# A change to a kernel

A Trainium2 kernel in Tile for eight cores. Each change is traced through the code before it is run; then its result is given, and at the end why.

## The inputs

From the reference program:

~~~python
D_MODEL = 2048
BATCH = 1
SEQ = 512
DEPTH = 1
N_MIXERS = 2
N_HEADS = 16
HEAD_DIM = 128
N_KV_GROUPS = 4
HEADS_PER_GROUP = N_HEADS // N_KV_GROUPS
CMP_BLOCK = 32
CMP_STRIDE = 16
CMP_HIDDEN = 2 * HEAD_DIM
SEL_BLOCK = 64
SEL_TOPK = 16
WINDOW = 512
Q_BLOCK = 128
N_GATES = 3
KV_WIDTH = N_KV_GROUPS * HEAD_DIM
NSA_IN_COLS = N_HEADS * HEAD_DIM + 6 * KV_WIDTH + N_GATES * N_HEADS
REL_BUCKETS = 32
REL_MAX_DIST = 128
SSM_GROUP = 16
SSM_GROUPS = D_MODEL // SSM_GROUP
SSM_STATE = 64
D_FF = ((8 * D_MODEL + 2) // 3 + 255) // 256 * 256
N_NSA_LAYERS = (DEPTH + N_MIXERS - 1) // N_MIXERS
N_S5_LAYERS = DEPTH // N_MIXERS
RMS_EPS = 1e-6
NEG_INF = -1e30
FORCE_SCORE = 1e9
kernel_name = "nsa_s5_interleaved_hybrid"
~~~

The reference program's inputs, by name, type and shape, before any split over the cores:

~~~text
x: bfloat16 [1, 512, 2048]
rel_bias: bfloat16 [32, 16]
mix_norm_g: bfloat16 [1, 2048]
ffn_norm_g: bfloat16 [1, 2048]
final_norm_g: bfloat16 [2048]
nsa_w_in: bfloat16 [1, 2048, 5168]
nsa_w_out: bfloat16 [1, 2048, 2048]
cmp_pos_k: bfloat16 [1, 32, 128]
cmp_w1_k: bfloat16 [1, 4096, 256]
cmp_w2_k: bfloat16 [1, 256, 128]
cmp_pos_v: bfloat16 [1, 32, 128]
cmp_w1_v: bfloat16 [1, 4096, 256]
cmp_w2_v: bfloat16 [1, 256, 128]
s5_A_re: bfloat16 [0, 128, 64]
s5_A_im: bfloat16 [0, 128, 64]
s5_log_dt: bfloat16 [0, 128]
s5_B_re: bfloat16 [0, 128, 64, 16]
s5_B_im: bfloat16 [0, 128, 64, 16]
s5_C_re: bfloat16 [0, 128, 16, 64]
s5_C_im: bfloat16 [0, 128, 16, 64]
s5_D: bfloat16 [0, 2048]
s5_w_glu: bfloat16 [0, 2048, 4096]
ffn_w_in: bfloat16 [1, 2048, 11264]
ffn_w_out: bfloat16 [1, 5632, 2048]
~~~

## The kernel

This version passes the check below.

~~~python
import math
import numpy as np
from concourse import mybir
import concourse.bass as bass
BF = mybir.dt.bfloat16
FH = mybir.dt.float16
F32 = mybir.dt.float32
I32 = mybir.dt.int32
AF = mybir.ActivationFunctionType
ALU = mybir.AluOpType
AX = mybir.AxisListType
ET = mybir.EngineType
D = 2048
EPS = 1e-6
NEG = -1e30
SCALE = 128.0 ** -0.5
GROUPS = [list(range(8))]
HB = ((2, 3), (0, 1))
CH = ((0, 4), (4, 6), (6, 8))
KB = 1024
EXP_SET = "natural_log_exp_and_others"
def input_shard_spec():
    all8 = ("core_a", "core_b", "hbm")
    return {
        "rel_bias": (None, all8),
        "nsa_w_out": (None, None, all8),
        "ffn_w_out": (None, None, all8),
        "ffn_norm_g": (None, all8),
        "final_norm_g": (all8,),
    }
def bucket_onehot():
    t = np.zeros((33, 1024), np.float32)
    for k in range(1024):
        dist = 511 - k
        if dist < 0:
            t[32, k] = NEG
            continue
        if dist < 16:
            b = dist
        else:
            v = np.float32(np.log(np.float32(dist) / np.float32(16))) / np.float32(math.log(8.0)) * np.float32(16)
            b = min(16 + int(v), 31)
        t[b, k] = 1.0
    return t
class Bump:
    def __init__(self, pool, base):
        self.pool, self.at, self.rings = pool, base, {}
    def take(self, shape, dt, bufs=1):
        n = int(np.prod(shape[1:])) * mybir.dt.size(dt)
        n = (n + 31) // 32 * 32
        off = self.at
        self.at += n * bufs
        return off
    def tile(self, shape, dt, name):
        return self.pool.tile(shape, dt, name=name, offset=self.take(shape, dt))
    def ring(self, shape, dt, name, bufs):
        off = self.take(shape, dt, bufs)
        return lambda: self.pool.tile(shape, dt, name=name, tag=name, bufs=bufs, offset=off)
def kernel(tc, ins, outs):
    nc = tc.nc
    with tc.sbuf_pool(name="sb", bufs=1) as S, tc.tile_pool(name="ps", bufs=1, space=bass.MemoryType.PSUM) as PS, \
            tc.tile_pool(name="dr", bufs=1, space=bass.MemoryType.DRAM) as DR:
        with tc.manual_schedule(engines={ET.PE, ET.Activation, ET.DVE, ET.Pool, ET.SP}):
            body(tc, nc, ins, outs[0], S, PS, DR)
def body(tc, nc, ins, out, S, PS, DR):
    V_, T_, A_, G_ = nc.vector, nc.tensor, nc.scalar, nc.gpsimd
    nc.scalar.preload_act_table_set(EXP_SET)
    pid = nc.partition_id()
    grp = pid // 2
    par = pid % 2
    oth = 1 - par
    x = ins["x"][0]
    w_in = ins["nsa_w_in"][0].rearrange("(k p) n -> p k n", p=128)
    f_in = ins["ffn_w_in"][0].rearrange("(k p) n -> p k n", p=128)
    f_out = ins["ffn_w_out"][0]
    def mm_ps():
        return PS.tile([128, 512], F32, name="mm", tag="mm", bufs=3)
    def pt_ps():
        return PS.tile([128, 512], F32, name="pt", tag="pt", bufs=2)
    def o_ps():
        return PS.tile([128, 512], F32, name="ops", tag="ops", bufs=2)
    def sm_ps():
        return PS.tile([128, 512], F32, name="sm", tag="sm", bufs=1)
    P = Bump(S, 0)
    wo = P.tile([128, 16, 256], BF, "wo")
    wf = P.tile([128, 16, 1408], BF, "wf")
    xc = P.tile([128, 4, 256], BF, "xc")
    idf = P.tile([128, 128], F32, "idf")
    idb = P.tile([128, 128], BF, "idb")
    idh = P.tile([128, 128], FH, "idh")
    pairm = P.tile([128, 128], F32, "pairm")
    onesf = P.tile([128, 128], F32, "onesf")
    onesb = P.tile([128, 1], BF, "onesb")
    epst = P.tile([128, 1], F32, "epst")
    g2f = P.tile([128, 2], F32, "g2f")
    g3 = P.tile([128, 256], BF, "g3")
    cpay = P.tile([128, 160], FH, "cpay")
    cg = P.tile([128, 8, 160], FH, "cg")
    opay = [P.tile([128, 2, 256], FH, f"opay{h}") for h in range(2)]
    hpay = [P.tile([128, 258], F32, f"hpay{h}") for h in range(2)]
    hb = [P.tile([128, 2, 256], BF, f"hb{h}") for h in range(2)]
    R2 = [P.tile([128, 256], F32, f"R2{h}") for h in range(2)]
    hq = [P.tile([128, 512], BF, f"hq{h}") for h in range(2)]
    hpb = [t[:].bitcast(BF) for t in hpay]
    B0 = P.at
    B = Bump(S, B0)
    xg = [B.tile([128, 8, 2 * (b - a), 64], FH, f"xg{q}") for q, (a, b) in enumerate(CH)]
    wq = B.tile([128, 16, 256], BF, "wq")
    wc = B.tile([128, 16, 128], BF, "wc")
    wk = B.tile([128, 16, 128], BF, "wk")
    wv = B.tile([128, 16, 128], BF, "wv")
    w1 = B.tile([128, 32, 256], BF, "w1")
    kg = B.tile([128, 8, 512], FH, "kg")
    vg = B.tile([128, 8, 512], FH, "vg")
    xT = [B.tile([128, 2 * (b - a), 512], FH, f"xT{q}") for q, (a, b) in enumerate(CH)]
    E0 = max(B0 + int(82.5 * KB), B.at)
    E = Bump(S, E0)
    strip = E.tile([128, 2, 896], F32, "strip")
    qT = E.tile([128, 2, 512], FH, "qT")
    kcp = [E.tile([128, 32, 16], FH, f"kcp{a}") for a in range(2)]
    w2 = E.tile([128, 2, 128], BF, "w2")
    pos = E.tile([32, 128], BF, "pos")
    posT = E.tile([128, 32], F32, "posT")
    wgc = E.tile([128, 16, 6], BF, "wgc")
    kown = E.tile([128, 512], FH, "kown")
    vown = E.tile([128, 4, 128], FH, "vown")
    koth = E.tile([128, 512], FH, "koth")
    voth = E.tile([128, 4, 128], FH, "voth")
    gt = E.tile([128, 4, 6], F32, "gt")
    rsum = [E.tile([128, 2, 4], F32, f"rsum{b}") for b in range(2)]
    rinv = [E.tile([128, 2, 4], F32, f"rinv{b}") for b in range(2)]
    rowm = E.tile([128, 1], F32, "rowm")
    grow2 = E.tile([2, 128], BF, "grow2")
    E1 = Bump(S, E.at)
    E2 = Bump(S, E.at)
    xt = E1.tile([128, 1024], BF, "xt")
    xa = [E1.tile([128, 4, 128], F32, f"xa{q}") for q in range(2)]
    drs = E1.tile([64, 64], F32, "drs")
    warm = E1.tile([128, 512], BF, "warm")
    junk = E1.tile([128, 2, 512], BF, "junk")
    xp = [E1.tile([128, 2 * (b - a), 64], FH, f"xp{q}") for q, (a, b) in enumerate(CH)]
    ssq = E1.tile([128, 2], F32, "ssq")
    lnr = E1.tile([128, 1], F32, "lnr")
    rst = E1.tile([128, 1], F32, "rst")
    grow = E1.tile([16, 128], BF, "grow")
    g1T = E1.tile([128, 16], F32, "g1T")
    oh = E1.tile([33, 1024], BF, "oh")
    rb = E1.tile([33, 2], BF, "rb")
    usb = E1.tile([2, 1024], BF, "usb")
    sflip = E1.tile([128, 2, 896], BF, "sflip")
    jb = E1.tile([128, 128], BF, "jb")
    wg = E1.tile([128, 16, 48], BF, "wg")
    ud = DR.tile([2, 1024], BF, name="ud")
    SYNC = mybir.DependencyInfo(mybir.DependencyClass.Sync, mybir.DependencyReason.DATA)
    def load(dst, src, after=None, eng=None, **kw):
        d = (eng or nc.sync).dma_start(out=dst, in_=src, **kw)
        if after is not None:
            tc.add_manual_dep(d.ins, after.ins.name, SYNC, reason="load keeps the DMA engines free for an earlier send")
        return d
    for h, eng in ((0, nc.sync), (1, nc.scalar)):
        load(xt[h * 64:(h + 1) * 64, :], x[bass.ds(pid * 64, 64), h * 1024:(h + 1) * 1024], eng=eng)
    load(rb[0:32, :], ins["rel_bias"][:, :], eng=nc.scalar)
    load(wk[:], w_in[:, :, bass.ds(grp * 128 + par * 1024 + 3072, 128)], eng=nc.scalar)
    for nm, cond in (("k", par == 0), ("v", par == 1)):
        load(pos[:], ins["cmp_pos_" + nm][0], cond=cond)
    wqs = w_in[:, :, bass.ds(pid * 256, 256)]
    load(wq[:, 0:4], wqs[:, 0:4], eng=nc.scalar)
    ohd = nc.inline_tensor(bucket_onehot(), name="bucket_onehot")
    load(grow[:], ins["mix_norm_g"][0].rearrange("(k p) -> k p", p=128), eng=nc.gpsimd)
    V_.memset(warm[:], 0.0)
    ps = o_ps()
    for n in range(6):
        T_.matmul(ps[:], lhsT=warm[:, 0:128], rhs=warm[:], start=True, stop=True)
    G_.memset(onesf[:], 1.0)
    G_.dma_start(out=oh[:], in_=ohd[:, :])
    V_.memset(rb[32:33, :], 1.0)
    V_.memset(epst[:], EPS)
    V_.memset(onesb[:], 1.0)
    V_.memset(cpay[:], 0.0)
    G_.affine_select(out=idf[:], in_=onesf[:], compare_op=ALU.is_equal, fill=0.0, base=0, pattern=[[-1, 128]], channel_multiplier=1)
    V_.tensor_copy(idb[:], idf[:])
    V_.tensor_copy(pairm[:], idf[:])
    V_.tensor_tensor(pairm[:, 0:64], pairm[:, 0:64], idf[:, 64:128], op=ALU.add)
    V_.tensor_tensor(pairm[:, 64:128], pairm[:, 64:128], idf[:, 0:64], op=ALU.add)
    V_.tensor_copy(idh[:], idf[:])
    G_.affine_select(out=jb[:], in_=onesf[:], compare_op=ALU.is_equal, fill=0.0, base=-127, pattern=[[1, 128]], channel_multiplier=1)
    G_.affine_select(out=rowm[:], in_=onesf[:, 0:1], compare_op=ALU.is_ge, fill=0.0, base=-31, pattern=[[0, 1]], channel_multiplier=1)
    class Coll:
        def __init__(self, shared, sems):
            self.cm = tc.collective(replica_groups=GROUPS, shared_outs=[t[:] for t in shared], sems=sems)
            self.cc = self.cm.__enter__()
            self.sems = list(self.cc.sems)
        def bcast(self, dst, src, pattern="R p f -> S p R f", sizes=None):
            sem = self.sems.pop(0)
            inc = self.cc.remote_dma_broadcast_einops(dst, src, remote_sem=sem, repeat=pattern, sizes=sizes)
            self.cc.wait_inc(sem, inc, acquire=[dst])
            return self.cc.last_trigger
        def close(self):
            self.cm.__exit__(None, None, None)
    c1 = Coll(xg + [kg, vg, cg], 6)
    A_.activation(junk[:, 0], xt[:, 0:512], AF.Square, accum_out=ssq[:, 0:1])
    V_.tensor_tensor_reduce(out=junk[:, 1], in0=xt[:, 512:1024], in1=xt[:, 512:1024], scale=1.0, scalar=0.0,
                            op0=ALU.mult, op1=ALU.add, accum_out=ssq[:, 1:2])
    gp = sm_ps()[:].bitcast(BF)
    T_.transpose(gp[:, 0:16], grow[:], idb[0:16, 0:16])
    V_.tensor_copy(g1T[:], gp[:, 0:16])
    sp = mm_ps()
    tps = []
    for q in range(2):
        ps = pt_ps()[:].bitcast(BF)[:, 0:512].rearrange("p (m f) -> p m f", m=4)
        tps.append(ps)
        for m in range(4):
            T_.transpose(ps[:, m], xt[:, (4 * q + m) * 128:(4 * q + m + 1) * 128], idb[:])
        if q == 0:
            T_.matmul(sp[:, 0:1], lhsT=pairm[:], rhs=ssq[:, 0:1], start=True, stop=False)
            T_.matmul(sp[:, 0:1], lhsT=pairm[:], rhs=ssq[:, 1:2], start=False, stop=True)
    A_.activation(lnr[:], sp[:, 0:1], AF.Ln, bias=epst[:], scale=1.0 / D)
    A_.activation(rst[:], lnr[:], AF.Exp, scale=-0.5)
    A_.activation(drs[:], idf[0:64, 0:64], AF.Copy, scale=rst[0:64])
    rp = mm_ps()
    T_.matmul(rp[:, 0:64], lhsT=onesf[0:64, :], rhs=drs[:], start=True, stop=True)
    for q in range(2):
        gv = g1T[:].rearrange("p (h m) -> p m h", h=2)[:, 4 * q:4 * q + 4]
        V_.tensor_tensor(xa[q][:].rearrange("p m (h t) -> p m h t", h=2), tps[q].rearrange("p m (h t) -> p m h t", h=2),
                         gv.unsqueeze(3).broadcast_to([128, 4, 2, 64]), op=ALU.mult)
    for q, (a, b) in enumerate(CH):
        txp = V_.tensor_tensor(xp[q][:].rearrange("p (h m) t -> p h m t", h=2),
                               xa[a // 4][:, a % 4:a % 4 + b - a].rearrange("p m (h t) -> p h m t", h=2),
                               rp[:, 0:64].unsqueeze(1).unsqueeze(1).broadcast_to([128, 2, b - a, 64]), op=ALU.mult)
        c1.bcast(xg[q][:], xp[q][:], "R p k t -> S p R k t")
    for i in range(2):
        ups = mm_ps()
        T_.matmul(ups[0:2, :], lhsT=rb[:], rhs=oh[:, i * 512:(i + 1) * 512], start=True, stop=True)
        A_.copy(usb[:, i * 512:(i + 1) * 512], ups[0:2, :])
    A_.dma_start(out=ud[:], in_=usb[:])
    gp = sm_ps()[:].bitcast(BF)
    T_.transpose(gp[:, 0:32], pos[:], idb[0:32, 0:32])
    V_.tensor_copy(posT[:], gp[:, 0:32])
    ps = o_ps()
    for n in range(13):
        T_.matmul(ps[:], lhsT=warm[:, 0:128], rhs=warm[:], start=True, stop=True)
    load(wq[:, 4:8], wqs[:, 4:8], after=txp)
    load(wq[:, 8:16], wqs[:, 8:16])
    load(wg[:], w_in[:, :, 5120:5168])
    uap = ud[:]
    for j in range(2):
        load(sflip[:, j], bass.AP(tensor=uap.tensor, offset=uap.offset + j * 1024, ap=[[1, 128], [1, 896]]))
    ORD = [8 * h + m for a, b in CH for h in range(2) for m in range(a, b)]
    def chunk(k):
        q = [q for q, (a, b) in enumerate(CH) if a <= k % 8 < b][0]
        a, b = CH[q]
        return q, (k // 8) * (b - a) + k % 8 - a
    def X(k):
        q, i = chunk(k)
        return xg[q][:, :, i, :]
    def proj(lhs, ps, fill=None, order=ORD):
        for n, k in enumerate(order):
            T_.matmul(ps[:], lhsT=lhs(k), rhs=X(k), start=n == 0, stop=n == 15)
            if fill and n in fill:
                fill[n]()
    for q in range(len(CH)):
        V_.tensor_copy(xT[q][:].rearrange("p k (r t) -> p k r t", r=8), xg[q][:].rearrange("p r k t -> p k r t"))
    ps = mm_ps()
    proj(lambda k: wk[:, k, :], ps)
    tk = A_.copy(kown[:], ps[:])
    c1.bcast(kg[:], kown[:])
    for n, col in enumerate((pid * 2, pid * 2 + 16 + par * 16, pid * 2 + 32 - par * 16)):
        G_.tensor_copy(wgc[:, :, 2 * n:2 * n + 2], wg[:, :, bass.ds(col, 2)])
    load(wc[:], w_in[:, :, bass.ds(grp * 128 + par * 512 + 2048, 128)], after=tk)
    for nm, cond in (("k", par == 0), ("v", par == 1)):
        load(w1[:], ins["cmp_w1_" + nm][0].rearrange("(l p) n -> p l n", p=128), cond=cond)
        load(w2[:], ins["cmp_w2_" + nm][0].rearrange("(h p) d -> p h d", p=128), cond=cond)
    load(wv[:], w_in[:, :, bass.ds(grp * 128 + par * 1024 + 3584, 128)])
    load(grow2[:], ins["ffn_norm_g"][0].rearrange("(k p) -> k p", p=128))
    load(xc[:], x.rearrange("(t p) d -> p t d", p=128)[:, :, bass.ds(pid * 256, 256)])
    load(wo[:], ins["nsa_w_out"][0].rearrange("(k p) n -> p k n", p=128))
    ps = o_ps()
    proj(lambda k: wq[:, k, 0:128], ps, order=range(16))
    A_.activation(qT[:, 0], ps[:], AF.Copy, scale=SCALE)
    def flip(j):
        for i in range(2):
            fps = pt_ps()
            T_.matmul(fps[:, 0:448], lhsT=jb[:], rhs=sflip[:, j, i * 448:(i + 1) * 448], start=True, stop=True)
            (A_.copy if i else V_.tensor_copy)(strip[:, j, i * 448:(i + 1) * 448], fps[:, 0:448])
    def xtok(k, t):
        q, i = chunk(k)
        return xT[q][:, i, t * 128:(t + 1) * 128]
    flip(0)
    ps = sm_ps()
    for t in range(4):
        for k in range(16):
            T_.matmul(ps[:, 18 - 6 * t:24 - 6 * t], lhsT=xtok(k, t), rhs=wgc[:, k, :], start=k == 0, stop=k == 15)
    V_.tensor_scalar(gt[:].rearrange("p t c -> p (t c)"), ps[:, 0:24], -1.0, 40.0, op0=ALU.mult, op1=ALU.min)
    gates = gt
    def sigmoid_neg(v):
        A_.activation(v, v, AF.Exp)
        A_.activation(v, v, AF.Ln, bias=1.0)
        A_.activation(v, v, AF.Exp, scale=-1.0)
    sigmoid_neg(gt[:])
    V_.tensor_tensor(gt[:, 3, 0:2], gt[:, 3, 0:2], rowm[:].broadcast_to([128, 2]), op=ALU.mult)
    prob_ring = {(j, i, b): E2.take([128, 128 * (i + 1)], FH) for b in range(2) for j in range(2) for i in range(4)}
    s_ring = E2.ring([128, 512], F32, "s", 3)
    nm_ring = E2.ring([128, 1], F32, "nm", 4)
    pT_at = {k: E2.take([128, 128 * (k[1] + 1)], FH) for k in prob_ring}
    dg_ring = E2.ring([128, 128], FH, "dgm", 6)
    hx = E2.tile([128, 2, 31], F32, "hx")
    h2 = E2.tile([128, 2, 31], F32, "h2")
    hgl = E2.tile([128, 2, 31], FH, "hgl")
    kcc = E2.tile([128, 31], FH, "kcc")
    vcc = E2.tile([31, 128], FH, "vcc")
    scs = E2.tile([128, 2, 4, 31], F32, "scs")
    cmx = E2.tile([128, 8], F32, "cmx")
    csum = E2.tile([128, 2, 4], F32, "csum")
    pc = E2.tile([128, 2, 4, 31], F32, "pc")
    pcn = E2.tile([128, 2, 4, 31], FH, "pcn")
    pcT = [E2.tile([31, 2, 256], FH, f"pcT{h}") for h in range(2)]
    kT = [kown, koth]
    VV = [vown, voth]
    prob = {}
    spsum = {}
    def u_S(j, i, b):
        n = 128 * (i + 1)
        ps = spsum[j, i, b] = mm_ps()
        T_.matmul(ps[:, 0:n], lhsT=qT[:, j, i * 128:(i + 1) * 128], rhs=kT[b][:, 0:n], start=True, stop=True)
    def softmax(j, i, b):
        n = 128 * (i + 1)
        ps = spsum[j, i, b]
        s, nm = s_ring(), nm_ring()
        V_.tensor_tensor_reduce(out=s[:, 0:n], in0=ps[:, 0:n], in1=strip[:, j, 384 - 128 * i:512], scale=-1.0,
                                scalar=1e38, op0=ALU.add, op1=ALU.min, accum_out=nm[:])
        p = S.tile([128, n], FH, name=f"p{j}{i}{b}", offset=prob_ring[j, i, b])
        A_.activation(p[:], s[:, 0:n], AF.Exp, bias=nm[:], scale=-1.0, accum_out=rsum[b][:, j, 3 - i:4 - i])
        prob[j, i, b] = p
    def hidden(ht):
        for l in range(32):
            T_.matmul(hps[:, ht, 0:31], lhsT=w1[:, l, ht * 128:(ht + 1) * 128], rhs=kcp[l // 16][:, l // 16:l // 16 + 31, l % 16],
                      start=l == 0, stop=l == 31)
    hps = sm_ps()[:].rearrange("p (a f) -> p a f", a=2)
    chain = []
    def step():
        if chain:
            for f in chain.pop(0):
                f()
    diag, pTs, touched = {}, {}, set()
    def u_diag(j, i, b, eng):
        dg = diag[j, i, b] = dg_ring()
        r = rinv[b][:, j, 3 - i:4 - i]
        V_.reciprocal(r, rsum[b][:, j, 3 - i:4 - i])
        eng.tensor_scalar(dg[:], idh[:], r, gates[:, 3 - i, 2 + 2 * b + j:3 + 2 * b + j], op0=ALU.mult, op1=ALU.mult)
    def u_T(j, i, b):
        pp = pTs[j, i, b] = pt_ps()
        for s in range(i + 1):
            T_.matmul(pp[:, s * 128:(s + 1) * 128], lhsT=prob[j, i, b][:, s * 128:(s + 1) * 128], rhs=diag[j, i, b][:], start=True, stop=True)
    def u_evac(j, i, b, eng):
        pp, n = pTs[j, i, b], 128 * (i + 1)
        pT = pTs[j, i, b] = S.tile([128, n], FH, name=f"pT{j}{i}{b}", offset=pT_at[j, i, b])
        eng(pT[:, 0:n], pp[:, 0:n])
    def u_V(j, i, b):
        h = 1 - i // 2
        at = j * 256 + (i % 2) * 128
        for s in range(i + 1):
            T_.matmul(ops[h][:, at:at + 128], lhsT=VV[b][:, s, :], rhs=pTs[j, i, b][:, s * 128:(s + 1) * 128],
                      start=h not in touched, stop=False, skip_group_check=True)
            touched.add(h)
    tasks = [(j, i, b) for j in range(2) for b in range(2) for i in range(4)]
    evac_eng = []
    dve = act = 0
    for _, i, _ in tasks:
        n = 128 * (i + 1)
        dve += n * 1.05 + 400
        act += n * 0.85 + 300
        if dve + n < act + n:
            evac_eng.append(V_.tensor_copy)
            dve += n * 1.05 + 60
        else:
            evac_eng.append(A_.copy)
            act += n * 0.85 + 50
    def live(t):
        return 0 <= t < 16
    def iteration(t):
        if t == 2:
            V_.tensor_copy(koth[:], kg[:, bass.ds(grp * 2 + oth, 1), :].rearrange("p o f -> p (o f)"))
        for u in range(t, min(t + 3, 16 if t > 6 else 8)):
            if tasks[u] not in spsum:
                u_S(*tasks[u])
        if live(t):
            softmax(*tasks[t])
        if live(t - 2):
            u_diag(*tasks[t - 2], G_ if t - 2 < 13 else V_)
        step()
        step()
        if live(t - 4):
            u_evac(*tasks[t - 4], evac_eng[t - 4])
        step()
        if live(t - 3):
            u_T(*tasks[t - 3])
    def cmp_pay():
        cps = sm_ps()
        for ht in range(2):
            T_.matmul(cps[:, 0:31], lhsT=w2[:, ht, :], rhs=hgl[:, ht, :], start=ht == 0, stop=ht == 1)
        for ht in range(2):
            T_.matmul(cps[0:31, 128:256], lhsT=hgl[:, ht, :], rhs=w2[:, ht, :], start=ht == 0, stop=ht == 1)
        V_.tensor_copy(cpay[:, 0:31], cps[:, 0:31])
        last = V_.tensor_copy(cpay[0:31, 32:160], cps[0:31, 128:256])
        c1.bcast(cg[:], cpay[:])
        load(wf[:, :, 0:256], f_in[:, :, bass.ds(pid * 704, 256)], after=last)
    sa = strip[:]
    sv = scs[:].rearrange("p j i c -> p (j i) c")
    cs_ = []
    def score_mm():
        V_.tensor_copy(kcc[:], cg[:, bass.ds(grp * 2, 1), 0:31].rearrange("p o f -> p (o f)"))
        V_.tensor_copy(vcc[:], cg[0:31, bass.ds(grp * 2 + 1, 1), 32:160].rearrange("p o f -> p (o f)"))
        cs = sm_ps()[:, 0:256].rearrange("p (a f) -> p a f", a=8)
        cs_.append(cs)
        for j in range(2):
            for i in range(4):
                T_.matmul(cs[:, 4 * j + 3 - i, 0:31], lhsT=qT[:, j, i * 128:(i + 1) * 128], rhs=kcc[:], start=True, stop=True)
    def score_add():
        bv = bass.AP(tensor=sa.tensor, offset=sa.offset + 31, ap=[list(sa.ap[0]), [896, 2], [128, 4], [16, 31]])
        V_.tensor_tensor(scs[:], cs_[0][:, :, 0:31].rearrange("p (j i) c -> p j i c", j=2), bv, op=ALU.add)
    cmp_steps = [
        [lambda: V_.tensor_copy(hx[:], hps[:, :, 0:31])],
        [lambda: V_.scalar_tensor_tensor(h2[:], hx[:], 0.044715, hx[:], op0=ALU.mult, op1=ALU.mult),
         lambda: V_.scalar_tensor_tensor(h2[:], h2[:], 1.0, hx[:], op0=ALU.add, op1=ALU.mult)],
        [lambda: V_.tensor_scalar(h2[:], h2[:], -1.5957691216057308, 40.0, op0=ALU.mult, op1=ALU.min)],
        [lambda: A_.activation(h2[:], h2[:], AF.Exp)],
        [lambda: A_.activation(h2[:], h2[:], AF.Ln, bias=1.0)],
        [lambda: A_.activation(h2[:], h2[:], AF.Exp, scale=-1.0)],
        [lambda: V_.tensor_tensor(hgl[:], h2[:], hx[:], op=ALU.mult)],
        [cmp_pay],
    ]
    def cmp_softmax():
        score_mm()
        score_add()
        V_.tensor_reduce(cmx[:], sv, axis=AX.X, op=ALU.max)
        V_.tensor_tensor(sv, sv, cmx[:].unsqueeze(2).broadcast_to([128, 8, 31]), op=ALU.subtract)
        A_.activation(pc[:], scs[:], AF.Exp)
        V_.tensor_reduce(csum[:], pc[:], axis=AX.X, op=ALU.add)
        V_.reciprocal(csum[:], csum[:])
        V_.tensor_tensor(csum[:], csum[:], gates[:, :, 0:2].rearrange("p i j -> p j i"), op=ALU.mult)
        V_.tensor_tensor(pcn[:], pc[:], csum[:].unsqueeze(3).broadcast_to([128, 2, 4, 31]), op=ALU.mult)
    iteration(0)
    flip(1)
    ps = o_ps()
    proj(lambda k: wq[:, k, 128:256], ps, {2 + 3 * n: (lambda t=n + 1: iteration(t)) for n in range(5)})
    A_.activation(qT[:, 1], ps[:], AF.Copy, scale=SCALE)
    ps = o_ps()
    proj(lambda k: wc[:, k, :], ps, {1 + 3 * n: (lambda t=n + 6: iteration(t)) for n in range(5)})
    for a in range(2):
        V_.tensor_tensor(kcp[a][:], ps[:].rearrange("p (c l) -> p c l", l=16),
                         posT[:, 16 * a:16 * a + 16].unsqueeze(1).broadcast_to([128, 32, 16]), op=ALU.add)
    nxt = 11
    for t in range(4):
        ps = o_ps()
        for k in range(16):
            T_.matmul(ps[:, 0:128], lhsT=xtok(ORD[k], t), rhs=wv[:, ORD[k], :], start=k == 0, stop=k == 15)
            if t * 16 + k == 1:
                hidden(0)
                hidden(1)
                chain.extend(cmp_steps)
            if t * 16 + k in (4, 15, 26, 37, 48):
                iteration(nxt)
                nxt += 1
        A_.copy(vown[:, t, :], ps[:, 0:128])
    c1.bcast(vg[:], vown[:].rearrange("p t f -> p (t f)"))
    for t in range(16, 20):
        iteration(t)
    assert not chain
    ops = [o_ps(), o_ps()]
    def cmp_T(h):
        pp = pt_ps()
        for j in range(2):
            for m in range(2):
                T_.matmul(pp[0:31, j * 256 + m * 128:j * 256 + (m + 1) * 128], lhsT=pcn[:, j, 3 - HB[h][m], :], rhs=idh[:], start=True, stop=True)
        (V_.tensor_copy if h else A_.copy)(pcT[h][:].rearrange("p j f -> p (j f)"), pp[0:31, :])
    to = []
    def cmp_V(h):
        for j in range(2):
            T_.matmul(ops[h][:, j * 256:(j + 1) * 256], lhsT=vcc[:], rhs=pcT[h][:, j], start=False, stop=True, skip_group_check=True)
        to.append((V_.tensor_copy if h else A_.copy)(opay[h][:].rearrange("p j f -> p (j f)"), ops[h][:]))
        c2.bcast(og[h][:], opay[h][:], "R p j f -> S p R j f")
    for h in range(2):
        for j in range(2):
            for i in HB[h]:
                u_V(j, i, 0)
    cmp_softmax()
    V_.tensor_copy(voth[:].rearrange("p t f -> p (t f)"), vg[:, bass.ds(grp * 2 + oth, 1), :].rearrange("p o f -> p (o f)"))
    for h in range(2):
        for j in range(2):
            for i in HB[h]:
                u_V(j, i, 1)
    c1.close()
    L = Bump(S, B0)
    og = [L.tile([128, 8, 2, 256], FH, f"og{h}") for h in range(2)]
    L = Bump(S, B0 + 22 * KB)
    pieces = [(0, 1), (2, 3), (4,)]
    ffg = [[L.tile([128, 8, len(p_), 256], BF, f"ffg{h}{n}") for n, p_ in enumerate(pieces)] for h in range(2)]
    ftg = [L.tile([128, 4, 256], BF, f"ftg{h}") for h in range(2)]
    hg = [L.tile([128, 8, 258], F32, f"hg{h}") for h in range(2)]
    assert L.at <= E0, (L.at, E0)
    hgb = [t[:].bitcast(BF) for t in hg]
    c2 = Coll(og + hg + [t for a in ffg for t in a] + ftg, 12)
    cmp_T(0)
    cmp_T(1)
    cmp_V(0)
    cmp_V(1)
    load(wf[:, :, 768:1024], f_in[:, :, bass.ds(pid * 704 + 5632, 256)], after=to[1])
    gp = sm_ps()[:].bitcast(BF)
    T_.transpose(gp[:, 0:2], grow2[:], idb[0:2, 0:2])
    V_.tensor_copy(g2f[:], gp[:, 0:2])
    for h in range(2):
        for ct in range(2):
            ps = mm_ps()
            reg = ps[:, 0:256]
            cs = slice(ct * 256, (ct + 1) * 256)
            for t in range(2):
                T_.matmul(reg[:, t * 128:(t + 1) * 128], lhsT=xc[:, HB[h][t], ct * 128:(ct + 1) * 128], rhs=idb[:],
                          start=t == 0, stop=False, skip_group_check=True)
            for k in range(16):
                T_.matmul(reg, lhsT=wo[:, k, ct * 128:(ct + 1) * 128], rhs=og[h][:, k // 2, k % 2, :], start=False, stop=k == 15,
                          skip_group_check=True)
            A_.activation(hq[h][:, cs], reg, AF.Square)
            V_.tensor_scalar(hpb[h][:, cs], reg, g2f[:, ct:ct + 1], None, op0=ALU.mult)
            A_.copy(hb[h][:, ct], reg)
        st = sm_ps()
        for t in range(2):
            for ct in range(2):
                T_.matmul(st[:, t:t + 1], lhsT=hq[h][:, ct * 256 + t * 128:ct * 256 + (t + 1) * 128], rhs=onesb[:], start=ct == 0, stop=ct == 1)
        th = V_.tensor_copy(hpay[h][:, 256:258], st[:, 0:2])
        c2.bcast(hg[h][:], hpay[h][:])
        if h == 0:
            load(wf[:, :, 256:512], f_in[:, :, bass.ds(pid * 704 + 256, 256)], after=th)
            load(wf[:, :, 1024:1280], f_in[:, :, bass.ds(pid * 704 + 5632 + 256, 256)])
    w3 = S.tile([128, 44, 256], BF, name="w3", offset=B0)
    load(wf[:, :, 512:704], f_in[:, :, bass.ds(pid * 704 + 512, 192)], after=th)
    load(wf[:, :, 1280:1408], f_in[:, :, bass.ds(pid * 704 + 5632 + 512, 128)])
    load(wf[:, :, 704:768], f_in[:, :, bass.ds(pid * 704 + 5632 + 640, 64)])
    load(g3[:], ins["final_norm_g"][:].partition_broadcast(128))
    for R in range(8):
        load(w3[:, R * 5:(R + 1) * 5, :], f_out[R * 704:R * 704 + 640, :].rearrange("(i p) n -> p i n", p=128))
        load(w3[R * 16:(R + 1) * 16, 40:44, :], f_out[R * 704 + 640:(R + 1) * 704, :].rearrange("(p f) n -> p f n", f=4))
    F = Bump(S, E0)
    ta_r = F.ring([128, 256], F32, "ta", 2)
    sa_r = F.ring([128, 256], F32, "sa", 2)
    ub_r = F.ring([128, 256], F32, "ub", 2)
    d2_r = F.ring([128, 2, 128], F32, "d2", 2)
    ss_r = F.ring([128, 2], F32, "ss8", 2)
    ffp = [[F.tile([128, len(p_), 256], BF, f"ffp{h}{n}") for n, p_ in enumerate(pieces)] for h in range(2)]
    fft = [F.tile([64, 256], BF, f"fft{h}") for h in range(2)]
    fpay = [F.tile([128, 129], F32, f"fpay{c}") for c in range(4)]
    fg = [F.tile([128, 8, 129], F32, f"fg{c}") for c in range(4)]
    fs_r = F.ring([128, 1], F32, "fs", 2)
    fj_r = F.ring([128, 256], BF, "fj", 2)
    ot_r = F.ring([128, 8, 256], BF, "ot", 2)
    rs_i, rs_y, rs_a = (F.ring([128, 2], d_, n_, 1) for d_, n_ in ((I32, "rsi"), (F32, "rsy"), (F32, "rsa")))
    assert F.at <= int(207.5 * KB), F.at
    assert max(E1.at, E2.at) <= int(207.5 * KB), (E1.at, E2.at)
    def rsqrt(v):
        i0, y, a = rs_i(), rs_y(), rs_a()
        V_.tensor_scalar(i0[:], v.bitcast(I32), 1, None, op0=ALU.logical_shift_right)
        V_.tensor_scalar(y[:].bitcast(I32), i0[:], -1, 0x5F3759DF, op0=ALU.mult, op1=ALU.add)
        for it in range(3):
            V_.scalar_tensor_tensor(a[:], y[:], -0.5, y[:], op0=ALU.mult, op1=ALU.mult)
            V_.tensor_tensor(a[:], a[:], v, op=ALU.mult)
            V_.scalar_tensor_tensor(y[:] if it < 2 else v, a[:], 1.5, y[:], op0=ALU.add, op1=ALU.mult)
    cnt = [0]
    def ffin(h, col):
        ps = mm_ps() if cnt[0] % 2 else pt_ps()
        cnt[0] += 1
        for k in range(16):
            T_.matmul(ps[:, 0:256], lhsT=wf[:, k, col:col + 128],
                      rhs=hgb[h][:, k // 2, (k % 2) * 256:(k % 2) * 256 + 256], start=k == 0, stop=k == 15)
        return ps
    def stat(h):
        ss8 = ss_r()
        V_.tensor_reduce(ss8[:], hg[h][:, :, 256:258].rearrange("p r t -> p t r"), axis=AX.X, op=ALU.add)
        if h == 0:
            A_.activation(ss8[:], ss8[:], AF.Ln, bias=epst[:], scale=1.0 / D)
            A_.activation(ss8[:], ss8[:], AF.Exp, scale=-0.5)
        else:
            V_.tensor_scalar(ss8[:], ss8[:], 1.0 / D, EPS, op0=ALU.mult, op1=ALU.add)
            rsqrt(ss8[:])
        d2 = d2_r()
        for t in range(2):
            V_.tensor_scalar(d2[:, t], idf[:], ss8[:, t:t + 1], None, op0=ALU.mult)
        return d2
    def stat_mm(h, d2):
        rps = sm_ps()
        T_.matmul(rps[:, 0:256], lhsT=onesf[:], rhs=d2[:].rearrange("p t f -> p (t f)"), start=True, stop=True)
        V_.tensor_copy(R2[h][:], rps[:, 0:256])
    def gate_up(h, pa, pb, rows_b, n, dst):
        ta, sa, ub_ = ta_r(), sa_r(), ub_r()
        V_.tensor_tensor(ta[0:n], pa, R2[h][0:n], op=ALU.mult)
        A_.activation(sa[0:n], ta[0:n], AF.Silu)
        V_.tensor_tensor(ub_[0:n], pb, R2[h][rows_b:rows_b + n], op=ALU.mult)
        V_.tensor_tensor(dst, ub_[0:n], sa[0:n], op=ALU.mult)
    d2 = stat(0)
    for h in range(2):
        for n, p_ in enumerate(pieces):
            for m, i in enumerate(p_):
                pa = ffin(h, i * 128)
                if n == 0 and m == 0:
                    stat_mm(h, d2)
                pb = ffin(h, 768 + i * 128)
                gate_up(h, pa[:, 0:256], pb[:, 0:256], 0, 128, ffp[h][n][:, m])
            c2.bcast(ffg[h][n][:], ffp[h][n][:], "R p j f -> S p R j f")
            if h == 0 and n == 1:
                d2 = stat(1)
        ps = ffin(h, 640)
        gate_up(h, ps[0:64, 0:256], ps[64:128, 0:256], 64, 64, fft[h][:])
        c2.bcast(ftg[h][:], fft[h][:], "R (p f) c -> S (R p) f c", {"f": 4})
    c2.close()
    c3 = Coll(fg, 4)
    nc.scalar.preload_act_table_set(EXP_SET)
    def final(c):
        fs = fs_r()
        V_.tensor_reduce(fs[:], fg[c][:, :, 128], axis=AX.X, op=ALU.add)
        A_.activation(fs[:], fs[:], AF.Ln, bias=epst[:], scale=1.0 / D)
        A_.activation(fs[:], fs[:], AF.Exp, scale=-0.5)
        ot = ot_r()
        tb = HB[c // 2][c % 2]
        fb = fg[c][:].bitcast(BF)
        V_.tensor_scalar(ot[:, 0:5], fb[:, 0:5, 0:256], fs[:], None, op0=ALU.mult)
        A_.activation(ot[:, 5:8], fb[:, 5:8, 0:256], AF.Copy, scale=fs[:])
        nc.sync.dma_start(out=out[0, tb * 128:(tb + 1) * 128, :], in_=ot[:].rearrange("p r f -> p (r f)"))
    for c in range(4):
        h, t = c // 2, c % 2
        tk = slice(t * 128, (t + 1) * 128)
        ps = o_ps()
        for ct in range(2):
            T_.matmul(ps[:, ct * 128:(ct + 1) * 128], lhsT=hb[h][:, ct, tk], rhs=idb[:], start=ct == 0, stop=False, skip_group_check=True)
        for f in range(4):
            T_.matmul(ps[:, 0:256], lhsT=ftg[h][:, f, tk], rhs=w3[:, 40 + f, :], start=False, stop=False, skip_group_check=True)
        for n, p_ in enumerate(pieces):
            for R in range(8):
                for m, i in enumerate(p_):
                    last = n == len(pieces) - 1 and R == 7 and m == len(p_) - 1
                    T_.matmul(ps[:, 0:256], lhsT=ffg[h][n][:, R, m, tk], rhs=w3[:, R * 5 + i, :], start=False, stop=last, skip_group_check=True)
        fj = fj_r()
        A_.activation(fj[:], ps[:, 0:256], AF.Square, accum_out=fpay[c][:, 128:129])
        V_.tensor_tensor(fpay[c][:].bitcast(BF)[:, 0:256], ps[:, 0:256], g3[:], op=ALU.mult)
        c3.bcast(fg[c][:], fpay[c][:])
        if c:
            final(c - 1)
    final(3)
    c3.close()
~~~

## The check

Each version is built for the chip and then run in the instruction-level simulator with its race detector on. The run must end, and the outputs must be finite and agree with the reference within bounds. A version can fail by a data race, a semaphore race, a deadlock, NaN or inf, wrong values, a read of memory that it has not written, or a refusal by the build. The simulator fills memory that was never written with NaN and refuses most reads of bytes that still belong to an earlier tile. Tile gives a tile its slot at its first write; tiles of one tag take their slots in the order in which the code first writes them, while other ready work may be reordered; a deadlock over slots is found when the kernel is built.

## Change 1, to the kernel above

~~~diff
--- before.py
+++ after.py
@@ -129,6 +129,8 @@
     gt = E.tile([128, 4, 6], F32, "gt")
     rsum = [E.tile([128, 2, 4], F32, f"rsum{b}") for b in range(2)]
     rinv = [E.tile([128, 2, 4], F32, f"rinv{b}") for b in range(2)]
+    sflip = E.tile([128, 2, 896], BF, "sflip")
+    jb = E.tile([128, 128], BF, "jb")
     rowm = E.tile([128, 1], F32, "rowm")
     grow2 = E.tile([2, 128], BF, "grow2")
     E1 = Bump(S, E.at)
@@ -147,8 +149,6 @@
     oh = E1.tile([33, 1024], BF, "oh")
     rb = E1.tile([33, 2], BF, "rb")
     usb = E1.tile([2, 1024], BF, "usb")
-    sflip = E1.tile([128, 2, 896], BF, "sflip")
-    jb = E1.tile([128, 128], BF, "jb")
     wg = E1.tile([128, 16, 48], BF, "wg")
     ud = DR.tile([2, 1024], BF, name="ud")
     SYNC = mybir.DependencyInfo(mybir.DependencyClass.Sync, mybir.DependencyReason.DATA)
@@ -267,10 +267,10 @@
     for n, col in enumerate((pid * 2, pid * 2 + 16 + par * 16, pid * 2 + 32 - par * 16)):
         G_.tensor_copy(wgc[:, :, 2 * n:2 * n + 2], wg[:, :, bass.ds(col, 2)])
     load(wc[:], w_in[:, :, bass.ds(grp * 128 + par * 512 + 2048, 128)], after=tk)
+    load(wv[:], w_in[:, :, bass.ds(grp * 128 + par * 1024 + 3584, 128)])
     for nm, cond in (("k", par == 0), ("v", par == 1)):
         load(w1[:], ins["cmp_w1_" + nm][0].rearrange("(l p) n -> p l n", p=128), cond=cond)
         load(w2[:], ins["cmp_w2_" + nm][0].rearrange("(h p) d -> p h d", p=128), cond=cond)
-    load(wv[:], w_in[:, :, bass.ds(grp * 128 + par * 1024 + 3584, 128)])
     load(grow2[:], ins["ffn_norm_g"][0].rearrange("(k p) -> k p", p=128))
     load(xc[:], x.rearrange("(t p) d -> p t d", p=128)[:, :, bass.ds(pid * 256, 256)])
     load(wo[:], ins["nsa_w_out"][0].rearrange("(k p) n -> p k n", p=128))
@@ -285,7 +285,6 @@
     def xtok(k, t):
         q, i = chunk(k)
         return xT[q][:, i, t * 128:(t + 1) * 128]
-    flip(0)
     ps = sm_ps()
     for t in range(4):
         for k in range(16):
@@ -306,8 +305,6 @@
     hx = E2.tile([128, 2, 31], F32, "hx")
     h2 = E2.tile([128, 2, 31], F32, "h2")
     hgl = E2.tile([128, 2, 31], FH, "hgl")
-    kcc = E2.tile([128, 31], FH, "kcc")
-    vcc = E2.tile([31, 128], FH, "vcc")
     scs = E2.tile([128, 2, 4, 31], F32, "scs")
     cmx = E2.tile([128, 8], F32, "cmx")
     csum = E2.tile([128, 2, 4], F32, "csum")
@@ -408,13 +405,11 @@
     sv = scs[:].rearrange("p j i c -> p (j i) c")
     cs_ = []
     def score_mm():
-        V_.tensor_copy(kcc[:], cg[:, bass.ds(grp * 2, 1), 0:31].rearrange("p o f -> p (o f)"))
-        V_.tensor_copy(vcc[:], cg[0:31, bass.ds(grp * 2 + 1, 1), 32:160].rearrange("p o f -> p (o f)"))
         cs = sm_ps()[:, 0:256].rearrange("p (a f) -> p a f", a=8)
         cs_.append(cs)
         for j in range(2):
             for i in range(4):
-                T_.matmul(cs[:, 4 * j + 3 - i, 0:31], lhsT=qT[:, j, i * 128:(i + 1) * 128], rhs=kcc[:], start=True, stop=True)
+                T_.matmul(cs[:, 4 * j + 3 - i, 0:31], lhsT=qT[:, j, i * 128:(i + 1) * 128], rhs=cg[:, bass.ds(grp * 2, 1), 0:31].rearrange("p o f -> p (o f)"), start=True, stop=True)
     def score_add():
         bv = bass.AP(tensor=sa.tensor, offset=sa.offset + 31, ap=[list(sa.ap[0]), [896, 2], [128, 4], [16, 31]])
         V_.tensor_tensor(scs[:], cs_[0][:, :, 0:31].rearrange("p (j i) c -> p j i c", j=2), bv, op=ALU.add)
@@ -439,26 +434,26 @@
         V_.reciprocal(csum[:], csum[:])
         V_.tensor_tensor(csum[:], csum[:], gates[:, :, 0:2].rearrange("p i j -> p j i"), op=ALU.mult)
         V_.tensor_tensor(pcn[:], pc[:], csum[:].unsqueeze(3).broadcast_to([128, 2, 4, 31]), op=ALU.mult)
-    iteration(0)
+    flip(0)
+    ps = o_ps()
+    proj(lambda k: wq[:, k, 128:256], ps, {2 + 3 * n: (lambda t=n: iteration(t)) for n in range(5)})
+    A_.activation(qT[:, 1], ps[:], AF.Copy, scale=SCALE)
     flip(1)
     ps = o_ps()
-    proj(lambda k: wq[:, k, 128:256], ps, {2 + 3 * n: (lambda t=n + 1: iteration(t)) for n in range(5)})
-    A_.activation(qT[:, 1], ps[:], AF.Copy, scale=SCALE)
-    ps = o_ps()
-    proj(lambda k: wc[:, k, :], ps, {1 + 3 * n: (lambda t=n + 6: iteration(t)) for n in range(5)})
+    proj(lambda k: wc[:, k, :], ps, {1 + 3 * n: (lambda t=n + 5: iteration(t)) for n in range(5)})
     for a in range(2):
         V_.tensor_tensor(kcp[a][:], ps[:].rearrange("p (c l) -> p c l", l=16),
                          posT[:, 16 * a:16 * a + 16].unsqueeze(1).broadcast_to([128, 32, 16]), op=ALU.add)
-    nxt = 11
+    nxt = 10
     for t in range(4):
         ps = o_ps()
         for k in range(16):
             T_.matmul(ps[:, 0:128], lhsT=xtok(ORD[k], t), rhs=wv[:, ORD[k], :], start=k == 0, stop=k == 15)
-            if t * 16 + k == 1:
+            if t * 16 + k == 13:
                 hidden(0)
                 hidden(1)
                 chain.extend(cmp_steps)
-            if t * 16 + k in (4, 15, 26, 37, 48):
+            if t * 16 + k in (4, 15, 26, 37, 48, 59):
                 iteration(nxt)
                 nxt += 1
         A_.copy(vown[:, t, :], ps[:, 0:128])
@@ -476,7 +471,7 @@
     to = []
     def cmp_V(h):
         for j in range(2):
-            T_.matmul(ops[h][:, j * 256:(j + 1) * 256], lhsT=vcc[:], rhs=pcT[h][:, j], start=False, stop=True, skip_group_check=True)
+            T_.matmul(ops[h][:, j * 256:(j + 1) * 256], lhsT=cg[0:31, bass.ds(grp * 2 + 1, 1), 32:160].rearrange("p o f -> p (o f)"), rhs=pcT[h][:, j], start=False, stop=True, skip_group_check=True)
         to.append((V_.tensor_copy if h else A_.copy)(opay[h][:].rearrange("p j f -> p (j f)"), ops[h][:]))
         c2.bcast(og[h][:], opay[h][:], "R p j f -> S p R j f")
     for h in range(2):
~~~

### Trace

1. The diff, hunk by hunk.
   - `sflip` (2·896·2 = 3584 B) and `jb` (256 B) move from bump E1 to E, so `rowm`, `grow2`, E1 and E2 shift by 3840 B.
   - The `wv` load moves ahead of the conditional `w1`/`w2` loads on the sync queue.
   - `flip(0)` moves below the gate code (tag `pt`, `strip[:,0]`).
   - `kcc` and `vcc` go. `score_mm` and `cmp_V` read `cg` through `bass.ds` on TensorE.
   - `iteration(0)` moves into the second `wq` projection, and `flip(1)` comes after that projection. The iteration indices shift by one, `nxt` starts at 10, `hidden` moves from 1 to 13, and a sixth slot 59 is added.

2. Space, in bytes.
   - P sums to 71136: `wo` 8192, `wf` 45056, `xc` 2048, the matrices `idf` to `onesf` 2048, three small tiles 96, `g3` 512, `cpay` 320, `cg` 2560, `opay` 2048, `hpay` 2112, and `hb`, `R2`, `hq` 6144.
   - B adds 86016, so `B.at` = 157152. This exceeds 71136+84480, so E0 = 157152.
   - E was 16960 and is now 20800, so E1 and E2 start at 177952.
   - E2 is prob 10240, s 6144, nm 128, pT 10240, dg 1536, hx/h2/hgl 640, scs 992, cmx and csum 64, pc 992, pcn 512, pcT 2048, which is 33536. The end is 211488.
   - The limit `int(207.5 * KB)` is 212480, so 992 B remain. E1 is 17600 and ends at 195552. `F.at` and `L.at` start from E0 and B0, which do not move. The assertions hold.

3. Overlap of E1 with E2. Does any E1 tile get read after an E2 tile is written over it?
   - `sflip` and `jb` were the only late readers, and they now sit in E, disjoint from E2.
   - `wg` now lies at E1+16064..17600, over s slot 2, the nm ring and the first pT tiles. Its last reader is `G_.tensor_copy(wgc[...], wg[...])`, written before every iteration.
   - The other E1 tiles (`xt`, `oh`, `usb`, `warm`) are last read before the projections. The E2 writers are ordered after these readers. No read comes too late.

4. `sflip` and `jb` writers. `jb` is written by `G_.affine_select(out=jb[:] ...)`; `sflip` by the two sync loads from `ud`, itself written by `A_.dma_start(out=ud[:], in_=usb[:])`. Both names are defined before these lines, and both flips come later. The bytes are written before use.

5. The `wv` load. It follows `load(wc[:], ..., after=tk)` on the same queue and touches only its own B tile. The consumer is the four-trip `wv` loop much later. Nothing else touches that tile in between.

6. Iterations. The first projection fires n = 2, 5, 8, 11, 14 with t = 0..4. The second fires n = 1, 4, 7, 10, 13 with t = 5..9. The `wv` loop fires at 4, 15, 26, 37, 48, 59 with t = 10..15. `range(16, 20)` finishes. All 0..19 occur once.
   - t=0: `u_S` for tasks 0, 1, 2 uses `qT[:,0]` and `kown`, both written earlier. `strip[:,0]` comes from `flip(0)`, now just ahead of the projection.
   - t=2: the `koth` copy precedes `u_S` of task 4, the first with b=1.
   - t=7: `range(7, 10)` writes tasks 8 and 9, which need `qT[:,1]`, written after t=4. `softmax(8)` needs `strip[:,1]`, written by `flip(1)` before t=5.
   - t=19: `u_evac` of task 15. Every operand has an earlier writer.

7. Tag `mm`, three slots. t=0 holds tasks 0, 1, 2; each later trip adds one after the previous softmax has read its own. At t=7, tasks 7, 8, 9 are live, exactly three. The projections use `ops`, so this count fits.

8. Tag `pt`, two slots, is the doubtful place: can `flip(1)` block on a tile whose reader is written later?
   - `u_T` of task 0 is written at t=3. At t=4 `u_evac` of task 0 comes first, then `u_T` of task 1. So at `flip(1)` task 1 holds one slot, and its evacuation is only at t=5.
   - The first `fps` takes the other slot and is copied out by `V_.tensor_copy`. The second `fps` needs a slot again.
   - Slots come from a free pool rather than a fixed rotation, so the slot just released by the first `fps` serves, and `A_.copy` then releases it. A strict rotation would demand task 1's slot and close a cycle, since t=5 is later on the engines.
   - With slots taken from whatever is free at the first write, two live tiles never exceed two slots. At t=5 `u_evac(1)` precedes `u_T(2)`. The free-pool allocation closes the question.

9. `hidden` at 13 and the `sm` tag (one slot). The gate tile is read by `V_.tensor_scalar` before `hps` is written. `kcp` and `w1` are written earlier.
   - The chain has 8 steps, three per iteration: t=11 takes 1 to 3, t=12 takes 4 to 6, t=13 takes 7 and 8. Step 1 reads `hps` before `cmp_pay` writes `cps`, and `assert not chain` holds.
   - The two `hidden` groups run one after the other in their own bank; the open `wv` group is in another. Under the Trainium skill's PSUM page a start clears bits only in its own bank and quadrants, so the partial sum survives.

10. `cg` as a TensorE operand in `score_mm`. Shape: 128 partitions by 31 FP16, the same dtype as `qT`; output 31 fp32 columns. The start is a multiple of 320 B, so the SBUF page's element alignment is met. Engines other than TensorE already use such `bass.ds` offsets; the Trainium skill does not say anything against a register offset here, and no printed line makes the operand illegal.
    - Does TensorE wait for arrival? `bcast` calls `wait_inc(sem, inc, acquire=[dst])`, and dst is `cg`. TensorE already reads `xg` straight after the same acquire, in `rhs=X(k)`. The removed DVE copies took no other wait with them.

11. `cg` in `cmp_V`: 31 partitions by 128, against `pcT` with 31 partitions, both starting at 0. Column 32 is 64 B in. `cpay[0:31, 32:160]` is written, the rest memset to zero.
    - This read comes after `c1.close()`. Could `cg` be overwritten by then? `cg` is in P, below B0, while `og`, `ffg`, `hg` begin at B0 or above, and `c2` does not list it. Only one broadcast ever targets it. TensorE also reads `ftg` and `ffg` after `c2.close()`, so a closed collective's tile stays readable.

12. Weighing. No order, space or initialisation fault was found. The riskiest new access is the second `fps` in `flip(1)`, closed by the first `fps` being copied out before it; next is the register-offset `cg` operand, closed by the acquire on `cg[:]` and its placement in P. The 992 B margin also holds. The forecast is a pass, the remaining doubt resting on slot choice and TensorE's dynamic operands.

Verdict before the run: it passes the check (chance of passing: 82 in 100).

### Result

The version passed the check.

## Why change 1 passed

A near version deadlocked:

~~~text
concourse.bass_interp.DeadlockException: Deadlock detected!
Tile nm_436 (needed by I-437, InstCustomDveAnt from kernel.py::326) is waiting for a slot of tag 'nm' (without tag= or offset=, a tile's tag is its name) of pool 'sb' (bufs=4); live tiles on the bytes of that tag's free slots: sflip_185.
Tile mm_443 (needed by I-444, InstMatmult from kernel.py::321) is waiting for a slot of tag 'mm' (without tag= or offset=, a tile's tag is its name) of pool 'ps' (bufs=3); all of that tag's slots are held by mm_429, mm_431, mm_433.
If the tiles on a line above must be live at the same time, raise bufs= for their tag or give some of them another tag.
[cut]
~~~

From that version to this one:

~~~diff
--- before.py
+++ after.py
@@ -130,4 +130,6 @@
     rsum = [E.tile([128, 2, 4], F32, f"rsum{b}") for b in range(2)]
     rinv = [E.tile([128, 2, 4], F32, f"rinv{b}") for b in range(2)]
+    sflip = E.tile([128, 2, 896], BF, "sflip")
+    jb = E.tile([128, 128], BF, "jb")
     rowm = E.tile([128, 1], F32, "rowm")
     grow2 = E.tile([2, 128], BF, "grow2")
@@ -148,6 +150,4 @@
     rb = E1.tile([33, 2], BF, "rb")
     usb = E1.tile([2, 1024], BF, "usb")
-    sflip = E1.tile([128, 2, 896], BF, "sflip")
-    jb = E1.tile([128, 128], BF, "jb")
     wg = E1.tile([128, 16, 48], BF, "wg")
     ud = DR.tile([2, 1024], BF, name="ud")
~~~

What could break is a late reader of an early tile whose bytes lie under a ring. `flip(1)` reads `sflip` only after the first projection has written `iteration(0)` to `iteration(4)`. In the near version `sflip = E1.tile(...)` covers bytes 16064 to 19648 of the space that E2 reuses, and the four `nm` slots are 16384 to 16512, all inside it. The first `softmax` owns `nm_436`, since none of the four slots can be given out while `sflip_185` is live: it cannot start until `flip(1)` frees that tile. Without it no `mm` tile is released, so `iteration(1)`'s `u_S` of task 3 finds all three slots taken (`mm_429, mm_431, mm_433`). `flip(1)` follows that matmul in TensorE's written order, which closes the cycle. The rule is in the message: a free slot whose bytes hold a live tile cannot be given out.

Here `sflip = E.tile([128, 2, 896], BF, "sflip")` lies below both E1 and E2, so `nm` never waits for it; `jb` moves likewise off the `pT` bytes.

The starting kernel had the same overlap, but wrote only `iteration(0)` before `flip(1)`: three `u_S` fill three `mm` slots without blocking, and two `pt` slots let both flip matmuls run and free `sflip`.

The trace in hindsight. The forecast was right. Step 3 decided it: it found `sflip` and `jb` to be the E1 tiles that are read late and saw that they now sit outside E2. It asked only whether a read comes too late and did not name the `nm`, `mm` and `flip(1)` cycle that the move prevents.

Step 7 is false in "each later trip adds one": t=6 adds none, since its range stops at 8, t=7 adds tasks 8 and 9, and t=14 and 15 add none. Its count of three live tiles at t=7 stands.

The byte sums of step 2 recount correctly, 992 B of margin included. Step 8 rested on slots being taken from the free pool; step 10 on a register-offset TensorE operand being legal. The pass settles both for this build and simulator; a chip was not run.

To carry over. When a reader of an early tile moves behind ring users that overlay its bytes, check whether the first ring tile must wait for that reader, and whether the reader's engine blocks earlier on a slot that only the ring user frees.
